# A change to a kernel

A Trainium2 kernel in raw Bass. Each change is traced through the code before it is run; then its result is given, and at the end why.

## The inputs

From the reference program:

~~~python
D_MODEL = 1024
BATCH = 1
SEQ = 256
DEPTH = 2
HEAD_DIM = 64
HEADS_PER_GROUP = 8
DILATION_GROUPS = ((128, 1), (512, 4), (2048, 16))
N_GROUPS = len(DILATION_GROUPS)
N_ATTN_HEADS = N_GROUPS * HEADS_PER_GROUP
QKV_WIDTH = N_ATTN_HEADS * HEAD_DIM
ATTN_OUT = HEADS_PER_GROUP * HEAD_DIM
CONV_WIDTH = D_MODEL
CONV_K = 3
D_FF = ((8 * D_MODEL // 3) + 127) // 128 * 128
IN_WIDTH = 3 * QKV_WIDTH + 3 * CONV_WIDTH + 2 * D_MODEL
NUM_BUCKETS = 32
MAX_DISTANCE = 2048
BLOCK = 128
N_SUB = 3
EPS = 1e-6
NEG_INF = -1e30
MLSTM_INNER = 2 * D_MODEL
MLSTM_HEADS = 4
MLSTM_HEAD_DIM = MLSTM_INNER // MLSTM_HEADS
MLSTM_CONV = 4
QKV_BLOCK = 4
MLSTM_CHUNK = 128
S5_GROUP = 16
S5_GROUPS = D_MODEL // S5_GROUP
S5_STATE = 64
S5_CHUNK = 128
DT_MIN = 0.001
DT_MAX = 0.1
D_FF_2 = 2816
N_EXPERTS = 8
TOP_K = 2
N_EVEN = (DEPTH + 1) // 2
N_ODD = DEPTH // 2
DEEPNORM_ALPHA = (2 * DEPTH) ** 0.25
DEEPNORM_BETA = (8 * DEPTH) ** -0.25
LN_EPS = 1e-5
_drawn_inputs = setup_inputs
def setup_inputs(seed=0):
    out = dict(first_inputs(seed))
    for name, value in second_inputs(seed + 1).items():
        if name != "x":
            out[name + "_2"] = value
    return out
def setup_inputs(seed=0):
    import zlib
    import numpy as np
    out = dict(_drawn_inputs(seed))
    spreads = {}
    factors = {'ada_b_2': 3.736,
     'ln_mix_g_2': 3.49,
     'ln_mix_b_2': 3.45,
     'ln_ffn_g_2': 3.708,
     'ln_ffn_b_2': 3.578,
     'mlstm_conv_b_2': 8.0,
     'mlstm_norm_w_2': 8.0,
     'mlstm_skip_2': 8.0,
     's5_lambda_re_2': 64.0,
     's5_lambda_im_2': 64.0,
     's5_b_re_2': 64.0,
     's5_b_im_2': 62.944,
     's5_c_re_2': 41.848,
     's5_c_im_2': 59.536,
     's5_log_dt_2': 60.096,
     's5_b_glu_2': 8.0}
    for name, (base, spread) in spreads.items():
        noise = np.random.default_rng([zlib.crc32(name.encode()), seed]).standard_normal(out[name].shape)
        drawn = base * np.exp(spread * noise) if base else spread * noise
        out[name] = __import__('jax').numpy.asarray(drawn.astype(out[name].dtype))
    for name, factor in factors.items():
        out[name] = (out[name] * factor).astype(out[name].dtype)
    return out
~~~

## The kernel

This version passes the check below. Parts that the changes do not touch are left out, as marked.

~~~python
from contextlib import ExitStack
import numpy as np
import concourse.bass as bass
from concourse import mybir
F32 = mybir.dt.float32
U32 = mybir.dt.uint32
I32 = mybir.dt.int32
ALU = mybir.AluOpType
ACT = mybir.ActivationFunctionType
AX = mybir.AxisListType.X
P = 128
D = 1024
S = 256
DEPTH = 2
DT = D // P
TT = S // P
# ... lines 17 to 25 left out
MT = 16
# ... lines 27 to 52 left out
class Linear:
    def __init__(self, chunks, groups, width, source, adas=0, head=0, order=None, fast=None, odd=0, **also):
        self.chunks, self.groups, self.width, self.source = chunks, groups, width, source
        self.adas, self.also, self.head = adas, also, head
        self.full, self.free = [0] * BANKS, [0] * BANKS
        self.at = []
        self.fast, self.fasts, self.odd = fast, 0 if fast is None else chunks - fast, odd
        self.pairs, self.depth = groups // 2, width // P // groups // 2
        for j in range(chunks):
            row = []
            if fast is not None and j >= fast:
                for b, many in zip(TRIOS[(j - fast) % len(TRIOS)], (3, 2, 1)):
# ... lines 65 to 78 left out
        self.order = [("main", 0)] * head + [(kind, n) for j in range(max(chunks, adas))
                                             for kind, n, many in (("ada", j, adas), ("main", j + head, chunks)) if n < many]
        if order:
            seen = {"main": 0, "ada": 0}
            self.order = []
            for c in order:
                kind = "main" if c == "m" else "ada"
                self.order.append((kind, seen[kind]))
                seen[kind] += 1
        self.main_at = {n: pos for pos, (kind, n) in enumerate(self.order) if kind == "main"}
        both = bool(chunks and adas)
        self.rounds = (min(chunks - head, adas) if both else max(chunks, adas)) // SLOTS if fast is None else 0
        self.step = 2 if both else 1
    def counts(self):
        c = {"chunk": self.chunks + self.adas, "of " + self.source: self.chunks, **self.also}
# ... lines 94 to 101 left out
class Rounds:
    def __init__(self, rounds, chunks, depth, source):
        self.rounds, self.depth, self.source = rounds, depth, source
        self.edges = [depth * sum(chunks[:c]) * P for c in range(len(chunks) + 1)]
        self.per_full, self.per_free = [0] * LIN, [0] * LIN
        self.at, n = [], 0
        for groups in chunks:
# ... lines 109 to 129 left out
class Made:
    def __init__(self, chunks):
        self.chunks = chunks
    def counts(self):
        return {"chunk": self.chunks, "free0": 4, "full0": 4, "free2": 4, "full2": 4}
# ... lines 135 to 142 left out
def stages():
    up_rms = lambda src, order: Linear(11, 4, 32 * P, src, order.count("a"), 1, order, 1, biased=2,
                                       token_sums=4, silu=10, mid=10, mid_sums=11)
    down = lambda src: Linear(4, 2, 44 * P, src)
    down_fast = lambda src: Linear(4, 2, 44 * P, src, 2, 0, "mamamm", 0, 1, x_tile=DT)
# ... lines 148 to 152 left out
    prologue = {
        "load_x": with_(uses(b0=1, b1=1, b2=1, b3=1), cond_in=16, cond_set=1, x_tile=DT),
        "bias_rows": uses(b4=1),
        "ada0": Linear(0, 4, 32 * P, "none", adas=4),
    }
    layer = {
        "norm0": norm, "up0": up_rms("up", "mmmammammammamm"), "down0": down_fast("down"),
        "norm1": norm,
        "qk": Linear(6, 4, 32 * P, "w_qk", 2, 1, "mmammamm", 1, biased=4, token_sums=4),
        "v": Linear(3, 4, 32 * P, "w_v", 2, 0, "mamam", 0),
        "logits0": logits,
        "ccch": Linear(4, 4, 32 * P, "w_ccch", 2, 0, "mamamm", 0, 1, u_set=4),
        "logits1": logits,
        "cb": Linear(2, 4, 32 * P, "w_cb"),
        "logits2": with_(logits, maxima=1),
        "gate_a": Linear(2, 4, 32 * P, "w_gates", 2), "mix0": mix,
        "gate_b": Linear(2, 4, 32 * P, "w_gates", gate_c=1), "mix1": mix,
        "weigh": with_(uses(b4=1), weighted=1), "mix2": with_(mix, **uses(b6=1, b7=1)),
        "conv_out": Linear(2, 4, 32 * P, "w_conv_out"),
        "combine": with_(uses(b4=1, b5=1), shares=2, mixed=MIX),
        "attn_out": Linear(1, 8, 32 * P, "w_attn_out", merged=DT),
        "wo": Linear(2, 4, 32 * P, "w_o"), "cond": {"cond_in": 16, "cond_set": 1},
        "norm2": norm, "up2": up_rms("up", "mmmmmammmammm"), "down2": down_fast("down"),
    }
# ... lines 177 to 183 stand in the diff
        "gates": with_(uses(b4=1), gate_rows=1, gate_size=1, gate_logs=1, rows=1),
        "vtok": Linear(1, 8, 16 * P, "m_v_again"),
        "rows_t": with_(uses(b4=1, b5=1, b6=1), floor=1, decays=1),
        "scores": uses(b0=1, b1=1, b2=1, b3=1),
        "numer": with_(uses(b0=2, b1=2, b2=2, b3=2, b7=1), mvar=MH, mroot=MH, mscale=MH),
        "h_t": with_(uses(b4=2, b5=2, b6=2, b7=2), mh=MT),
        "m_out": Linear(4, 2, 32 * P, "m_out", 3, order="mamamam"), "ln0": ln_fused,
        "up3": Linear(11, 4, 32 * P, "up_3", 11, order="ma" * 11, fast=1, token_sums=4, silu=10, mid=10), "down3": down("down_3"),
# ... lines 192 to 196 left out
        "glu": Linear(4, 4, 32 * P, "glu"), "ln2": with_(ln_fused, x_last=1),
        "router": with_(uses(b4=3, b5=1), top=1, ratio=1, gate=1, picked=1),
# ... lines 199 to 227 left out
        self.name, self.what, self.rep = name, plan.stage[name], rep
        self.base, self.period = plan.base[name], plan.period[name]
    def of(self, signal, k=0, i=0, per=0):
        n = self.base.get(signal, 0) + k
        for reg, step in ((self.rep, self.period.get(signal, 0)), (i, per)):
            if isinstance(reg, int):
                n = n + reg * step
            elif step:
                n = reg * step + n
        return n
# ... lines 238 to 248 left out
def walk(p, loop, main=None, ada=None):
# ... lines 250 to 252 left out
    for pos, (kind, n) in enumerate(lin.order):
        if pos in looped:
            if pos == lin.head:
                for i in loop(lin.rounds):
                    for q, (kind, n) in enumerate(lin.order[pos:pos + span]):
# ... lines 258 to 266 left out
def at(i, step, k):
    return i * step + k if not isinstance(i, int) else i * step + k
# ... lines 269 to 275 left out
    def count(self, but=0):
# ... lines 277 to 302 left out
def build(nc, dram, out, periods):
    plan = Plan()
    with ExitStack() as ctx:
# ... lines 306 to 313 left out
        work = sb("work", [P, 112 * S])
# ... lines 315 to 343 left out
        class Fast:
            def __init__(self, sums_at, stride, tokens_at, parts_at, both_at=0, both_stride=4 * S):
                self.sums_at, self.stride, self.parts_at, self.both_at = sums_at, stride, parts_at, both_at
                self.tokens_at, self.both_stride = tokens_at, both_stride
            def weight_sum(self, lin, parity, q):
                n = lin.pairs * lin.depth * P
                c = self.sums_at + parity * self.stride + q * n
                return work[:, c:c + n]
            def token_sum(self, depth, q):
                c = self.tokens_at + q * depth * P
                return work[:, c:c + depth * P].rearrange("p (k s) -> p k s", s=P)
            def parts(self, pairs, parity):
                c = self.parts_at + parity * 4 * pairs * P
                return work[:, c:c + 4 * pairs * P].rearrange("p (n g s) -> p n g s", n=4, g=pairs)
            def both(self, parity):
                c = self.both_at + parity * self.both_stride
                return work[:, c:c + 4 * S].rearrange("p (g t s) -> p g t s", g=2, t=2)
# ... lines 361 to 366 stand in the diff
                w = ring[:, slot, 0:lin.width].rearrange("p (b i n c) -> p b i n c", b=2, i=4, n=2)
                return w[:, 0, :, 0, :], w[:, 1, :, 0, :], w[:, 0, :, 1, :], w[:, 1, :, 1, :]
            if lin.groups == 4:
                w = ring[:, slot, 0:lin.width].rearrange("p (m b c) -> p m b c", m=4, b=2)
                return w[:, 0:2, 0, :], w[:, 0:2, 1, :], w[:, 2:4, 0, :], w[:, 2:4, 1, :]
            w = ring[:, slot, 0:lin.width].rearrange("p (m i b c) -> p m i b c", m=2, b=2, c=P)
# ... lines 373 to 400 left out
        xm, zs, xc = tiles(0, MT), tiles(16, MT), tiles(32, MT)
# ... lines 402 to 455 left out
        signal = {k: sem(k.replace(" ", "_")) for k in sorted(plan.total)
                  if k != "chunk" and not k.startswith("of ")}
        bank_free = [signal[f"free{b}"] for b in range(BANKS)]
# ... lines 459 to 472 left out
        dve_done = sem("dve_done")
        pool_done = sem("pool_done")
        block = ctx.enter_context(nc.Block())
        def place(name, rep=0):
            return Place(plan, name, rep)
        def reads(p, b, k=0, i=0, per=0):
            return p.of(f"free{b}", k + 1, i, per)
        def products(p, b, k=0, i=0, per=0):
            return p.of(f"full{b}", k + 1, i, per)
        def last_ada(p):
            return p.slot(p.what.order.index(("ada", p.what.adas - 1)))
        def group_end(p, j, m, i, where):
            if m == p.what.groups - 1:
                return chunk_done[where[0]], where[1] + 2
            b, k, _ = p.what.at[j][m]
            return bank_full[b], products(p, b, k, i, 0 if isinstance(i, int) else p.what.per_full[b])
        def round_end(p, c, m, i, after=0):
            n, b, k, _ = p.what.at[c][m]
# ... lines 491 to 498 left out
        def _(sp):
# ... lines 500 to 551 left out
        def _(pe):
# ... lines 553 to 575 left out
            def fast_chunk(p, j, where, area, block, sums_set=None, block_set=None):
                lin, n = p.what, j - p.what.fast
                slot = chunk_landed(where)
                (x_b, _, x_free), (y_b, _, y_free), (z_b, _, z_free) = lin.at[j]
# ... lines 580 to 597 left out
                pe.wait_ge(bank_free[x_b], reads(p, x_b, x_free))
                product(lin, x_b, tile_of(0, 0), first_block(0), True).then_inc(bank_full[x_b], 1)
# ... lines 600 to 604 left out
                product(lin, x_b, sum_of(1), tokens(1), False).then_inc(bank_full[x_b], 1)
# ... lines 606 to 610 left out
                product(lin, x_b, tile_of(1, 0), tokens(2), False).then_inc(bank_full[x_b], 1)
# ... lines 612 to 616 left out
                product(lin, x_b, tile_of(1, 1), tokens(3), False).then_inc(chunk_done[slot], 1)
            def linear(p, moving, ready=None, after=None, reads_k=None, rms_of=None, between=None, fast=None):
                lin = p.what
                depth = lin.width // P // lin.groups
                def chunk(j, i, where):
                    if lin.fast is not None and j >= lin.fast:
                        fast_chunk(p, j, where, *fast)
                        return
                    slot = chunk_landed(where)
                    for m in range(lin.groups):
                        b, _, k_free = lin.at[j][m]
                        pe.wait_ge(bank_free[b], reads(p, b, k_free, i, 0 if isinstance(i, int) else lin.per_free[b]))
                        if rms_of and j < lin.head:
                            for k in range(DT):
                                if m == 0:
                                    pe.wait_ge(signal["raw"], rms_of.of("raw", k + 1))
                                mm = pe.matmul(psum[:, b * 512:b * 512 + S + 1],
                                               ring[:, slot, (m * DT + k) * P:(m * DT + k + 1) * P], raw[:, k, :],
                                               start=(k == 0), stop=(k == DT - 1))
                            close(mm, p, j, m, slot)
                            if m == 0:
                                norm(rms_of)
                            continue
                        for k in range(depth):
                            if ready and j == lin.head and m == 0:
                                pe.wait_ge(signal["h"], ready.of("h", k + 1))
                            if reads_k and j == 0 and m == 0:
                                pe.wait_ge(*reads_k(k))
                            w = ring[:, slot, (m * depth + k) * P:(m * depth + k + 1) * P]
                            mm = pe.matmul(half(b), w, moving(k, j * lin.groups + m),
                                           start=(k == 0), stop=(k == depth - 1))
                        close(mm, p, j, m, slot)
                        if between and (j, m) in between:
                            between[j, m]()
                    if after and j in after:
                        after[j]()
                walk(p, loop, chunk)
# ... lines 654 to 659 left out
            def idle_products(p, many):
                pe.wait_ge(bank_free[7], reads(p, 7))
                for _ in range(many):
# ... lines 663 to 692 left out
            def ffn(up, down, area, ready=None, after=None, rms_of=None):
                first = up.what.fast
                mid_set = lambda n: (signal["mid"], up.of("mid", max(n - first, 0) + 1))
                linear(up, lambda k, n: h[:, k, :], ready, rms_of=rms_of,
                       fast=(area, h_block, lambda k: (signal["token_sums"], up.of("token_sums", k)),
                             (lambda k, i: (signal["h"], ready.of("h", 4 * k + i + 1))) if ready else None))
                linear(down, lambda k, n: mid[:, k, :], after=after,
                       reads_k=(lambda k: mid_set(k // 2)) if down.what.fast is None else None,
                       fast=(downs, lambda k, t: lambda i: mid[:, 2 * i + k, half_of_tokens[t]],
                             lambda k: (signal["mid_sums"], up.of("mid_sums", up.what.also["mid_sums"])),
                             lambda k, i: mid_set(i)))
            h_block = lambda k, t: lambda i: h[:, 4 * k + i, half_of_tokens[t]]
            def logits(p, g):
                for pair in range(HG // 2):
                    f = g * HG // 2 + pair
                    heads = [(LIN + n % LIN, slice(n % 2 * HD, n % 2 * HD + HD)) for n in (2 * pair, 2 * pair + 1)]
                    for b, _ in heads:
# ... lines 710 to 770 left out
            with pe.Fori(0, DEPTH) as l:
                on = lambda name: place(name, l)
                ffn(on("up0"), on("down0"), ups, on("norm0"), rms_of=on("norm0"))
                linear(on("qk"), lambda k, n: h[:, k, :], on("norm1"), rms_of=on("norm1"),
                       fast=(mixer, h_block, lambda k: (signal["token_sums"], on("qk").of("token_sums", k)),
                             lambda k, i: (signal["h"], on("norm1").of("h", 4 * k + i + 1))))
                linear(on("v"), None, fast=(mixer, h_block))
# ... lines 778 to 780 left out
                linear(on("ccch"), None, fast=(mixer, h_block))
                logits(on("logits1"), 1)
                linear(on("cb"), lambda k, n: h[:, k, :])
                logits(on("logits2"), 2)
                linear(on("gate_a"), lambda k, n: h[:, k, :])
                mix(on("mix0"), 0, on("logits0"))
                linear(on("gate_b"), lambda k, n: h[:, k, :])
                mix(on("mix1"), 1, on("logits1"))
                weigh(on("weigh"))
                mix(on("mix2"), 2, on("logits2"))
                linear(on("conv_out"), lambda k, n: conv_t[:, k, :],
                       between={(0, 0): lambda: spread(on("combine"), on("weigh"))})
                linear(on("attn_out"), lambda k, n: o_t[:, k, :],
                       reads_k=lambda k: (signal["mixed"], on("combine").of("mixed", k + 1)))
# ... lines 795 to 801 stand in the diff
            linear(place("k"), lambda k, n: xc[:, n, :])
            linear(place("vT"), lambda k, n: xm[:, n, :])
            p = place("gates")
            pe.wait_ge(mgate_in, 48)
            pe.wait_ge(bank_free[4], reads(p, 4))
            for b in range(LIN):
                pe.wait_ge(bank_free[b], reads(place("vT"), b))
# ... lines 809 to 825 left out
            for t in range(TT):
                for b in range(LIN):
                    m = t * LIN + b
                    pe.wait_ge(bank_free[b], reads(p, b, t))
                    for n in range(4):
                        f = 4 * b + n
                        mm = pe.matmul(bank(b)[:, n * P:(n + 1) * P], xm[:, f, t * P:(t + 1) * P],
# ... lines 833 to 908 left out
            linear(place("m_out"), lambda k, n: mh[:, k, :], reads_k=lambda k: (signal["mh"], place("h_t").of("mh", k + 1)))
# ... lines 910 to 998 left out
            linear(place("glu"), lambda k, n: h[:, k, :],
# ... lines 1000 to 1045 left out
            def up_rounds(p, gp, width):
                lin = p.what
                columns = ((0, P // 2), (P // 2, P)) if width <= NARROW else ((0, P),)
                with pe.Fori(0, lin.rounds) as i:
                    for c, members in enumerate(lin.at):
                        slot = chunk_landed(p.slot(c, i))
                        for m, (n, b, _, k_free) in enumerate(members):
# ... lines 1053 to 1065 left out
            def expert(e, width):
# ... lines 1067 to 1088 left out
                for b in range(LIN):
                    if b not in [bank_of for _, bank_of, _, _ in late] or b < lists:
                        pe.wait_ge(bank_free[b], reads(p, b))
                for side in range(2):
                    for part, (first, last) in enumerate(zip(down.edges, down.edges[1:])):
                        slot = chunk_landed(p.slot(side * down.parts + part))
                        if side == 0 and part == down.parts - 1:
                            for _, b, _, _ in late:
# ... lines 1097 to 1135 left out
        def _(act):
            steps = Steps(act, periods["act"])
            def evacuate(p, mine, do, dst=None):
                lin = p.what
                def chunk(j, i, where):
                    if lin.fast is not None and j >= lin.fast:
                        return
                    if j < lin.head:
                        for m in range(4):
                            b, _, k = lin.at[j][m]
                            act.wait_ge(bank_free[b], reads(p, b, k) + 1)
                            act.activation(dst[:, m, :], dst[:, m, :], ACT.Identity, bias=cols[:, m:m + 1])\
                                .then_inc(signal["biased"], 1)
                        return
                    for m in mine:
                        b, _, k = lin.at[j][m]
                        act.wait_ge(*group_end(p, j, m, i, where))
                        do(j, m, i, half(b)).then_inc(bank_free[b], 1)
                walk(p, loop_on(act), chunk)
            def parts_out(p, j, area, spent, between=None):
                lin, n = p.what, j - p.what.fast
                (x_b, x_full, _), (y_b, y_full, _), _ = lin.at[j]
                parts = area.parts(lin.pairs, (j + lin.odd) % 2)
                x_now, y_now = (two_columns(bank(b), lin.pairs) for b in (x_b, y_b))
                if spent:
                    act.wait_ge(*spent)
                act.wait_ge(bank_full[x_b], products(p, x_b, x_full))
                act.activation(parts[:, 0], x_now, ACT.Copy).then_inc(signal["copies"], 1)
                act.wait_ge(bank_full[x_b], products(p, x_b, x_full + 1))
                act.activation(parts[:, 1], x_now, ACT.Copy).then_inc(signal["copies"], 1)
                if between:
                    between()
                act.wait_ge(bank_full[y_b], products(p, y_b, y_full))
                act.activation(parts[:, 3], y_now, ACT.Copy).then_inc(signal["copies"], 1)
                act.wait_ge(bank_full[x_b], products(p, x_b, x_full + 2))
                act.activation(parts[:, 2], x_now, ACT.Copy).then_inc(signal["copies"], 1)
            def corner_out(p, j, out):
                x_b = p.what.at[j][0][0]
                slot, use = main_slot(p, j)
                act.wait_ge(chunk_done[slot], use + 2)
                act.activation(out, two_columns(bank(x_b), 2), ACT.Copy).then_inc(bank_free[x_b], 1)
            def twice_before(p, j, prev=None):
                if j - 2 >= p.what.fast:
                    return added(p, j - 2)
                return added(prev, prev.what.chunks - 2 + j) if prev else None
            def added(p, j):
                b, _, k = p.what.at[j][1]
                return bank_free[b], reads(p, b, k) + 1
            def gated_fast(p, buf, area):
                lin = p.what
                def silu(j):
                    x_b, _, k = lin.at[j][0]
                    act.wait_ge(*added(p, j))
                    act.wait_ge(bank_free[x_b], reads(p, x_b, k) + 1)
                    gates = area.both(j % 2)[:, 0]
                    act.activation(gates, gates, ACT.Silu).then_inc(signal["silu"], 1)
                def chunk(j, i, where):
                    if j < lin.fast:
                        gated_chunk(p, ACT.Silu, buf, j, i, where)
                        return
                    n = j - lin.fast
                    parts_out(p, j, area, twice_before(p, j))
# ... lines 1198 to 1201 left out
                    corner_out(p, j, area.both(j % 2)[:, :, 1, 0:P])
                walk(p, loop_on(act), chunk)
                silu(lin.chunks - 1)
# ... lines 1205 to 1210 left out
            def down_fast(p, up, after):
# ... lines 1212 to 1214 left out
                for j in range(p.what.chunks):
                    spent = twice_before(p, j, up) if j < 2 else (signal["x_tile"], p.of("x_tile", 2 * j - 2))
                    parts_out(p, j, downs, spent, (lambda: squares(j)) if j else None)
            def gated_chunk(p, func, buf, j, i, where):
                lin = p.what
                for m in (0, 2):
                    b, _, k = lin.at[j][m]
                    if j < lin.head:
                        act.wait_ge(bank_free[b], reads(p, b, k) + 1)
                        act.activation(buf[:, m // 2, :], buf[:, m // 2, :], func, bias=cols[:, m:m + 1])\
                            .then_inc(signal["biased"], 1)
# ... lines 1226 to 1229 left out
            def gated(p, func, buf, bias_col=None):
                lin = p.what
                def chunk(j, i, where):
                    for m in (0, 2):
                        b, _, k = lin.at[j][m]
                        if j < lin.head:
                            act.wait_ge(bank_free[b], reads(p, b, k) + 1)
                            act.activation(buf[:, m // 2, :], buf[:, m // 2, :], func, bias=cols[:, m:m + 1])\
                                .then_inc(signal["biased"], 1)
# ... lines 1239 to 1246 left out
            def norm(p, squared=0):
# ... lines 1248 to 1250 left out
                if p.name == "final_norm":
# ... lines 1252 to 1280 left out
            def mix(p):
                for n in range(1, HG, 2):
                    b = n % LIN
                    act.wait_ge(bank_full[b], products(p, b, n // LIN))
                    act.activation(prob_t[:, n, :], bank(b)[:, 0:3 * P], ACT.Copy).then_inc(bank_free[b], 1)
# ... lines 1286 to 1292 left out
            for l in steps.loop("layer", DEPTH):
# ... lines 1294 to 1299 left out
                evacuate(p, (0, 2), lambda j, m, i, ps: act.activation(qk[:, 4 * j + m, :], ps, ACT.Copy), qk)
                for j in range(p.what.fast, p.what.chunks):
                    parts_out(p, j, mixer, twice_before(p, j))
                    corner_out(p, j, qk[:, 4 * j + 2:4 * j + 4, 0:P])
                p = on("v")
                for j in range(p.what.chunks):
                    parts_out(p, j, mixer, twice_before(p, j, on("qk")))
                    corner_out(p, j, vtok[:, 0, j * 512 + S:(j + 1) * 512].rearrange("p (g s) -> p g s", g=2))
                p = on("ccch")
                for j in range(p.what.chunks):
                    parts_out(p, j, mixer, twice_before(p, j, on("v")))
                    if j > 1:
                        act.wait_ge(signal["u_set"], p.of("u_set", j - 1))
                    corner_out(p, j, mixer.both((j + 1) % 2)[:, :, 1, 0:P])
# ... lines 1314 to 1319 left out
                evacuate(on("gate_b"), range(4), lambda j, m, i, ps:
                         act.activation(sig_a[:, 4 * j + m, :], ps, ACT.Sigmoid))
# ... lines 1322 to 1324 left out
                for b in (4, 5):
                    act.wait_ge(bank_full[b], products(p, b))
                    act.activation(share[:, 2 * (b - 4):2 * (b - 4) + 2, :], bank(b), ACT.Copy).then_inc(signal["shares"], 1)
                for b in (4, 5):
                    act.wait_ge(signal["shares"], p.of("shares", b - 3))
                    act.sem_inc(bank_free[b], 1)
                p = on("cond")
                act.wait_ge(signal["cond_in"], p.of("cond_in", 16))
                act.activation(cond[:, :], cond[:, :], ACT.Silu).then_inc(signal["cond_set"], 1)
                norm(on("norm2"))
# ... lines 1335 to 1342 stand in the diff
                    act.wait_ge(signal["conv"], p.of("conv", f + 1))
                    e = act.activation(xc[:, f, :], xc[:, f, :], ACT.Silu, bias=vcol("mlstm_conv_b_2", f))
                    if f == MT - 1:
                        e.then_inc(signal["xc"], 1)
            p = place("z")
            for j in range(4):
                for m in range(4):
                    b = p.what.at[j][m][0]
                    act.wait_ge(*group_end(p, j, m, 0, p.slot(p.what.order.index(("main", j)))))
# ... lines 1352 to 1356 left out
            for name, dst in (("q", mq), ("k", mk), ("vT", mvt)):
                evacuate(place(name), range(0, 16, 2), lambda j, m, i, ps:
                         act.activation(dst[:, m, :], ps, ACT.Copy))
            p = place("gates")
            act.wait_ge(bank_full[4], products(p, 4))
            for k, lo in ((4, 64), (5, 96), (6, 32)):
                e = act.activation(row(k), psum[lo:lo + MH, 4 * 512:4 * 512 + S], ACT.Copy)
# ... lines 1364 to 1369 left out
            for t in range(TT):
                for b in (0, 2):
                    act.wait_ge(*group_end(p, 0, t * LIN + b, 0, p.slot(0)))
                    act.activation(mv[:, t, b * 512:(b + 1) * 512], bank(b), ACT.Copy).then_inc(bank_free[b], 1)
# ... lines 1374 to 1411 left out
            def magnitudes():
                slot, use = place("down3").slot(place("down3").what.chunks - 1)
                act.wait_ge(chunk_done[slot], use + 2)
                act.activation(mags, s5s[:, 24, :].unsqueeze(2).to_broadcast([P, ST, NB]), ACT.Copy)\
                    .then_inc(signal["s5_waves"], 1)
            def kernels_in():
# ... lines 1418 to 1421 left out
                act.activation(lags, ones[:, 0:1].to_broadcast([P, ST * P]), ACT.Copy, scale=0.0).then_inc(act_done, steps.one())
# ... lines 1423 to 1425 left out
                for b in (4, 7):
                    act.wait_ge(bank_full[b], products(kp, b))
                    first = 16 if b == 7 else 0
                    for j in range(SB):
                        for q in range(4):
                            e = act.activation(lags[32 * j:32 * j + 32, first + q:first + 16:4, 32 * j:P],
                                               bank(b)[32 * q:32 * q + 32, :].rearrange("p (f c) -> p f c", f=4)[:, :, 0:P - 32 * j],
                                               ACT.Copy)
# ... lines 1434 to 1436 left out
            def inputs_in(g):
# ... lines 1438 to 1442 left out
                act.activation(ring[:, slot, (g % 4) * 1024:(g % 4 + 1) * 1024], psum[:, b * 512:b * 512 + 1024],
                               ACT.Copy).then_inc(bank_free[b], 1)
# ... lines 1445 to 1454 left out
            for half_of in range(2):
                f = slice(4 * half_of, 4 * half_of + 4)
                act.wait_ge(signal["h"], place("ln1").of("h", 4 * half_of + 4))
                for j, q in us_act[half_of]:
                    act.activation(us[32 * j:32 * j + 32, f, q, :], by_step[32 * q:32 * q + 32, f, :, j],
                                   ACT.Copy).then_inc(signal["us_act"], 1)
# ... lines 1461 to 1474 left out
            for part, i in gelu_moves[:6]:
                act.activation(*gelu_move(part, i), ACT.Copy).then_inc(act_done, steps.one())
# ... lines 1477 to 1480 left out
            for j in range(4):
                for m in (0, 2):
                    b, _, k = p.what.at[j][m]
# ... lines 1484 to 1490 left out
            act.wait_ge(signal["top"], p.of("top", 1))
            act.activation(small[:, 128:130], small[:, 128:130], ACT.Exp).then_inc(signal["ratio"], 1)
            p = place("tokens")
            for b in range(LIN):
                act.wait_ge(bank_full[b], products(p, b))
                act.activation(h_tok[:, b // 2, (b % 2) * 512:(b % 2 + 1) * 512], bank(b), ACT.Copy).then_inc(bank_free[b], 1)
            for e in steps.loop("expert", NE):
                p = place("gather", e)
                for f in range(0, DT, 2):
                    b = LIN + f % LIN
                    act.wait_ge(bank_full[b], products(p, b, f // LIN))
                    act.activation(h[:, f, :], half(b), ACT.Copy).then_inc(bank_free[b], 1)
                p = place("upE", e)
                lin = p.what
                with act.Fori(0, lin.rounds // 2) as i:
                    for c, members in enumerate(lin.at):
                        for m, (n, b, _, k) in enumerate(members):
# ... lines 1508 to 1510 left out
                for side in range(2):
                    slot, use = p.slot((side + 1) * p.what.parts - 1)
                    act.wait_ge(chunk_done[slot], use + 2)
                    act.activation(y_pos[:, 1, side * 512:(side + 1) * 512], bank(2 * side + 1),
                                   ACT.Copy).then_inc(bank_free[2 * side + 1], 1)
            layer_norm(place("ln3"))
            p = place("store")
            for b in (1, 3):
                act.wait_ge(bank_full[b], products(p, b))
                act.activation(y_tok[:, b // 2, (b % 2) * 512:(b % 2 + 1) * 512], bank(b), ACT.Copy)\
                    .then_inc(y_set_act, 1)
        @block.vector
        def _(dve):
# ... lines 1524 to 1526 left out
            def loop(p):
                return lambda times: steps.loop(f"{p.name} chunks", times)
            def ada_sums(p, first=0):
                def chunk(n, i, where):
                    slot, use = where
                    dve.wait_ge(chunk_in[slot], use * 16 + 16)
                    for m in range(4):
                        c = first + 4 * n + m
                        col = ada_acc[:, c:c + 1] if isinstance(i, int) else ada_acc[:, bass.ds(i * 12 + c, 1)]
                        w = ring[:, slot, m * D:(m + 1) * D]
                        e = dve.scalar_tensor_tensor(w, w, 1.0, cond[:, :], ALU.mult, ALU.mult, accum_out=col)
                        if m < 3:
                            e.then_inc(dve_done, steps.one())
                    e.then_inc(chunk_done[slot], 1)
                return chunk
# ... lines 1542 to 1554 left out
            def evacuated(p, mine, do, dst=None, normalise=None, first_sums=None, other_sums=None):
                lin = p.what
                def chunk(j, i, where):
                    if j < lin.head:
                        for m in range(4):
                            raw_out(p, m, dst[:, m, :]).then_inc(bank_free[lin.at[j][m][0]], 1)
                            if m == 0:
                                normalise()
                            elif m == 2 and first_sums:
                                first_sums()
                        if other_sums:
                            other_sums()
                        return
                    for m in mine:
                        dve.wait_ge(*group_end(p, j, m, i, where))
                        do(j, m, i, half(lin.at[j][m][0])).then_inc(bank_free[lin.at[j][m][0]], 1)
                return chunk
            def evacuate(p, mine, do, sums=None, dst=None, normalise=None):
                walk(p, loop(p), evacuated(p, mine, do, dst, normalise), sums)
            def gated_chunk(p, buf, dst, j, i, where, normalise=None, first_sums=None, other_sums=None):
                lin = p.what
                if j < lin.head:
                    for m in range(4):
# ... lines 1578 to 1587 left out
                        dve.wait_ge(signal["biased"], p.of("biased", m // 2 + 1))
# ... lines 1589 to 1593 left out
                for m in (1, 3):
                    b, _, k = lin.at[j][m]
# ... lines 1596 to 1607 left out
            def first_two_sums(p, j, where, area, before=None):
                n, (slot, use) = j - p.what.fast, where
# ... lines 1610 to 1616 left out
            def other_two_sums(p, j, where, area):
                n, (slot, use) = j - p.what.fast, where
# ... lines 1619 to 1628 left out
            def first_token_sums(p, np, area):
                b11, b12, b21, b22, t1, t2, t3, t4 = token_operands(area)
                dve.wait_ge(signal["h"], np.of("h", DT))
                dve.tensor_tensor(t1, b12, b11, ALU.subtract).then_inc(signal["token_sums"], 1)
                dve.wait_ge(signal["token_sums"], p.of("token_sums", 1))
                dve.tensor_tensor(t2, b22, t1, ALU.subtract).then_inc(signal["token_sums"], 1)
            def other_token_sums(p, np, area):
                b11, b12, b21, b22, t1, t2, t3, t4 = token_operands(area)
                dve.tensor_tensor(t3, b22, b12, ALU.subtract).then_inc(signal["token_sums"], 1)
                dve.wait_ge(signal["token_sums"], p.of("token_sums", 2))
                dve.tensor_tensor(t4, b21, t2, ALU.subtract).then_inc(signal["token_sums"], 1)
            def token_sums(p, np, area):
# ... lines 1641 to 1652 left out
            def first_quadrant(p, j, area, pairs, out11=None):
                lin, n = p.what, j - p.what.fast
                z_b, z_full, _ = lin.at[j][2]
                parts = area.parts(pairs, (j + lin.odd) % 2)
                dve.wait_ge(signal["copies"], p.of("copies", 4 * n + 1))
                dve.wait_ge(bank_full[z_b], products(p, z_b, z_full))
                dve.tensor_tensor(parts[:, 0] if out11 is None else out11, parts[:, 0], two_columns(bank(z_b), pairs),
                                  ALU.add).then_inc(bank_free[z_b], 1)
            def quadrants(p, j, area, out12, out22):
                lin, n = p.what, j - p.what.fast
                _, (y_b, y_full, _), _ = lin.at[j]
                parts = area.parts(2, (j + lin.odd) % 2)
                dve.wait_ge(signal["copies"], p.of("copies", 4 * n + 4))
                dve.tensor_tensor(out22, parts[:, 2], parts[:, 3], ALU.add).then_inc(dve_done, steps.one())
                dve.wait_ge(bank_full[y_b], products(p, y_b, y_full + 1))
                dve.tensor_tensor(out12, parts[:, 1], two_columns(bank(y_b), 2), ALU.add).then_inc(bank_free[y_b], 1)
            def both_quadrants(p, j, area):
                both = area.both((j + p.what.odd) % 2)
                quadrants(p, j, area, both[:, :, 0, P:S], both[:, :, 1, P:S])
            def both_first(p, area):
                return lambda j: first_quadrant(p, j, area, 2, area.both((j + p.what.odd) % 2)[:, :, 0, 0:P])
            def first_weight_sums(p, area, prev):
                weight_sums(p, 0, main_slot(p, 0), area, main_slot(prev, prev.what.chunks - 2))
            def fast_stage(p, area, corner, chunk_end, sums=None, plain=None, np=None, prev=None, then=None):
                lin = p.what
                def twice_before(j):
                    if j - 2 >= lin.fast:
                        return main_slot(p, j - 2)
                    return main_slot(prev, prev.what.chunks - 2 + j) if prev else None
                for pos, (kind, j) in enumerate(lin.order):
                    if kind == "ada":
                        sums(j, 0, p.slot(pos))
                    elif j < lin.head:
                        def first_sums():
                            first_token_sums(p, np, area)
                            first_two_sums(p, 1, main_slot(p, 1), area)
                        def other_sums():
                            other_two_sums(p, 1, main_slot(p, 1), area)
                            other_token_sums(p, np, area)
                        plain(j, 0, p.slot(pos), first_sums, other_sums)
                    elif j == lin.fast - 1:
                        token_sums(p, np, area)
                    elif j > lin.head or not lin.head:
                        if j > lin.fast:
                            corner(j - 1)
                        if j or not prev:
                            weight_sums(p, j, p.slot(pos), area, twice_before(j))
                        if j > lin.fast:
                            chunk_end(j - 1)
                        elif j:
                            plain(j - 1, 0, main_slot(p, j - 1))
                corner(lin.chunks - 1)
                if then:
                    then()
                chunk_end(lin.chunks - 1)
            def gated_fast(p, buf, dst, np, area, sums=None, normalise=None, down=None):
                lin = p.what
                def gate_up(j):
                    n, both = j - lin.fast, area.both(j % 2)
# ... lines 1712 to 1721 left out
                def corner(j):
                    if j > lin.fast + 1:
                        dve.wait_ge(signal["mid"], p.of("mid", j - 1 - lin.fast))
# ... lines 1725 to 1729 left out
                fast_stage(p, area, corner, chunk_end, sums, plain, np,
                           then=(lambda: first_weight_sums(down, downs, p)) if down else None)
                gate_up(lin.chunks - 1)
            def down_fast(p, up, scale, after, sums, before_last):
                lin = p.what
                def chunk_end(j):
                    (x_b, _, x_free), (y_b, y_full, y_free), (z_b, z_full, z_free) = lin.at[j]
                    parts = downs.parts(1, (j + lin.odd) % 2)
                    f = 2 * j
                    if j == lin.chunks - 1:
# ... lines 1740 to 1759 left out
                    dve.scalar_tensor_tensor(x[:, f + 1, 0:P], bank(x_b)[:, 0:P], scale[:, f + 1:f + 2], x[:, f + 1, 0:P],
# ... lines 1761 to 1765 left out
                    dve.sem_inc(bank_free[x_b], 1)
                fast_stage(p, downs, lambda j: first_quadrant(p, j, downs, 1), chunk_end, sums, prev=up)
# ... lines 1768 to 1783 left out
            def add_to_x(p, scale, after):
                for j in range(p.what.chunks):
# ... lines 1786 to 1979 left out
            walk(p, loop(p), None, ada_sums(p))
# ... lines 1981 to 1985 left out
            for l in steps.loop("layer", DEPTH):
# ... lines 1987 to 1992 left out
                gated_fast(on("up0"), act2, mid, on("norm0"), ups, ada_sums(on("up0")), norm_mod(on("norm0")), on("down0"))
# ... lines 1994 to 1999 left out
                down_fast(on("down0"), on("up0"), gate_cols, on("norm1"), ada_sums(on("down0")), shift_1)
                def qk_end(j):
                    top, bottom = qk[:, 4 * j:4 * j + 2, :], qk[:, 4 * j + 2:4 * j + 4, :]
                    quadrants(on("qk"), j, mixer, top[:, :, P:S], bottom[:, :, P:S])
                fast_stage(on("qk"), mixer,
                           lambda j: first_quadrant(on("qk"), j, mixer, 2, qk[:, 4 * j:4 * j + 2, 0:P]), qk_end, ada_sums(on("qk")),
                           lambda j, i, where, *sums_between: evacuated(on("qk"), (1, 3), None, qk, norm_mod(on("norm1")),
                                                                        *sums_between)(j, i, where),
# ... lines 2008 to 2011 left out
                def v_end(j):
                    quadrants(on("v"), j, mixer, v_part(j, 1, 0), v_part(j, 1, 1))
                fast_stage(on("v"), mixer, lambda j: first_quadrant(on("v"), j, mixer, 2, v_part(j, 0, 0)), v_end, ada_sums(on("v"), 8), prev=on("qk"),
                           then=lambda: first_weight_sums(on("ccch"), mixer, on("v")))
                logits(on("logits0"), 0)
                def conv_input(j):
                    (x_b, _, x_free), (y_b, _, y_free), _ = on("ccch").what.at[j]
                    both = mixer.both((j + 1) % 2)
                    dve.wait_ge(bank_free[x_b], reads(on("ccch"), x_b, x_free) + 1)
# ... lines 2021 to 2030 left out
                fast_stage(on("ccch"), mixer, ccch_corner, ccch_end, ada_sums(on("ccch"), 16), prev=on("v"))
# ... lines 2032 to 2037 left out
                sums = ada_sums(gp)
# ... lines 2039 to 2083 left out
                gated_fast(on("up2"), act2, mid, on("norm2"), ups, ada_sums(on("up2")), norm_mod(on("norm2")), on("down2"))
# ... lines 2085 to 2088 left out
                    prepare_shift()
                down_fast(on("down2"), on("up2"), gate_cols, place("norm0", at(l, 1, 1)), ada_sums(on("down2")), shift_3)
            p = place("final_norm")
            x_complete(p)
            take_second(place("mod3"), 0, 2 * DT)
            mean_square(p, 5, EPS)
            def normalise_x():
# ... lines 2096 to 2103 stand in the diff
            for part in range(4):
                tiles_of = range(4 * part, 4 * part + 4)
                for f in tiles_of:
                    dve.tensor_scalar(xc[:, f, :], xm[:, f, :], vcol("mlstm_conv_w_2", (MC - 1) * MT + f),
                                      None, ALU.mult).then_inc(dve_done, steps.one())
                dve.wait_ge(dve_done, steps.count())
                for lag in range(1, MC):
                    for f in tiles_of:
                        e = dve.scalar_tensor_tensor(xc[:, f, lag:S], xm[:, f, 0:S - lag],
# ... lines 2113 to 2120 left out
                if part % 2:
                    p = place("z")
                    n = part // 2
                    ada_sums(p)(n, 0, p.slot(p.what.order.index(("ada", n))))
            for name, dst in (("q", mq), ("k", mk), ("vT", mvt)):
                evacuate(place(name), range(1, 16, 2), lambda j, m, i, ps: dve.tensor_copy(dst[:, m, :], ps))
# ... lines 2127 to 2248 left out
            walk(p, loop(p), add_chunk(p, mod1[:, 2 * DT:3 * DT], place("ln0")), ada_sums(p, DT))
# ... lines 2250 to 2257 left out
            gated_fast(place("up3"), act2, mid, place("ln0"), ups_3, ada_sums(place("up3"), 4))
# ... lines 2259 to 2443 left out
            for j in range(4):
                for m in (0, 2):
                    b, _, k = p.what.at[j][m]
# ... lines 2447 to 2465 left out
            top = small[:, 96:112].rearrange("p (t n) -> p t n", t=TT)
# ... lines 2467 to 2474 left out
            for t in range(TT):
                dve.max(top[:, t, :], lg[:, t, :]).then_inc(dve_done, steps.one())
            dve.wait_ge(dve_done, steps.count())
            for t in range(TT):
                dve.max_index(index8[:, t, :], top[:, t, :], lg[:, t, :]).then_inc(dve_done, steps.one())
            dve.wait_ge(dve_done, steps.count())
            dve.tensor_copy(idx, index8[:, :, :]).then_inc(dve_done, steps.one())
            dve.tensor_tensor(small[:, 128:130], top[:, :, 1], top[:, :, 0], ALU.subtract).then_inc(signal["top"], 1)
# ... lines 2483 to 2575 left out
        def _(pool):
# ... lines 2577 to 2701 left out
        "m_xm": by_tile(a["mlstm_w_in_2"][0][:, 0:MT * P], 4),
        "m_z": by_tile(a["mlstm_w_in_2"][0][:, MT * P:], 4),
# ... lines 2704 to 2743 left out
~~~

## The check

Each version is built for the chip and then run in the instruction-level simulator with its race detector on. The run must end, and the outputs must be finite and agree with the reference within bounds. A version can fail by a data race, a semaphore race, a deadlock, NaN or inf, wrong values, a read of memory that it has not written, or a refusal by the build. The simulator fills memory that was never written with NaN and refuses most reads of bytes that still belong to an earlier tile.

## Change 1, to the kernel above

~~~diff
--- before.py
+++ after.py
@@ -177,7 +177,7 @@
     second = {
         "final_norm": with_(norm, scaled=0, h=0),
         "mod3": {"h": DT},
-        "xm": Linear(4, 4, 32 * P, "m_xm", 4, 1, biased=4), "z": Linear(4, 4, 32 * P, "m_z", 2, order="mmamma"),
+        "xm": Linear(4, 4, 32 * P, "m_xm", 4, 1, "mmamaama", 1, biased=4, token_sums=4), "z": Linear(4, 4, 32 * P, "m_z", 2, order="mmamma"),
         "mconv": {"conv": MT, "xc": 1},
         "q": Linear(1, 16, 16 * P, "m_q"), "k": Linear(1, 16, 16 * P, "m_k"),
         "vT": Linear(1, 16, 16 * P, "m_v"),
@@ -361,6 +361,7 @@
         ups = Fast(69 * S, 33 * P, 24 * S, 102 * S, 54 * S)
         downs = Fast(69 * S, 33 * P, 32 * S, 102 * S, 54 * S)
         mixer = Fast(48 * S, 40 * S, 80 * S, 60 * S, 68 * S, 32 * S)
+        second_xm = Fast(72 * S, 12 * S, 96 * S, 104 * S)
         ups_3 = Fast(64 * S, 24 * P, 32 * S, 88 * S, 54 * S)
         def weight_blocks(lin, slot):
             if lin.source == "w_v":
@@ -795,7 +796,9 @@
                 linear(on("wo"), lambda k, n: merged[:, k, :],
                        reads_k=lambda k: (signal["merged"], on("attn_out").of("merged", k + 1)))
                 ffn(on("up2"), on("down2"), ups, on("norm2"), rms_of=on("norm2"))
-            linear(place("xm"), lambda k, n: h[:, k, :], place("mod3"), rms_of=place("final_norm"))
+            linear(place("xm"), lambda k, n: h[:, k, :], place("mod3"), rms_of=place("final_norm"),
+                   fast=(second_xm, h_block, lambda k: (signal["token_sums"], place("xm").of("token_sums", k)),
+                         lambda k, i: (signal["h"], place("mod3").of("h", 4 * k + i + 1))))
             linear(place("z"), lambda k, n: h[:, k, :])
             pe.wait_ge(signal["xc"], place("mconv").of("xc", 1))
             linear(place("q"), lambda k, n: xc[:, n, :])
@@ -1335,8 +1338,11 @@
                 gated_fast(on("up2"), act2, ups)
                 down_fast(on("down2"), on("up2"), place("norm0", at(l, 1, 1)))
             norm(place("final_norm"), DT - 2)
-            evacuate(place("xm"), (0, 2), lambda j, m, i, ps:
-                     act.activation(xm[:, at(i, 12, 4 * j + m), :], ps, ACT.Copy), xm)
+            p = place("xm")
+            evacuate(p, (0, 2), None, xm)
+            for j in range(p.what.fast, p.what.chunks):
+                parts_out(p, j, second_xm, twice_before(p, j))
+                corner_out(p, j, xm[:, 4 * j + 2:4 * j + 4, 0:P])
             def conv_out_act(part):
                 p = place("mconv")
                 for f in range(4 * part, 4 * part + 4):
@@ -2096,8 +2102,15 @@
                 norm(p, x, vcol("final_g", 0, DT))
                 modulate(0, DT)
             rest = VEC["ada_b_2"] + 2 * DT
-            evacuate(place("xm"), (1, 3), lambda j, m, i, ps:
-                     dve.tensor_copy(xm[:, at(i, 12, 4 * j + m), :], ps), ada_sums(place("xm")), xm, normalise_x)
+            def xm_end(j):
+                top, bottom = xm[:, 4 * j:4 * j + 2, :], xm[:, 4 * j + 2:4 * j + 4, :]
+                quadrants(place("xm"), j, second_xm, top[:, :, P:S], bottom[:, :, P:S])
+            fast_stage(place("xm"), second_xm,
+                       lambda j: first_quadrant(place("xm"), j, second_xm, 2, xm[:, 4 * j:4 * j + 2, 0:P]), xm_end,
+                       ada_sums(place("xm")),
+                       lambda j, i, where, *sums_between: evacuated(place("xm"), (1, 3), None, xm, normalise_x,
+                                                                    *sums_between)(j, i, where),
+                       place("mod3"))
             ada_next(place("xm"), (mod_next[:, 2 * DT:4 * DT], vec[:, rest:rest + 2 * DT], 2 * DT))
             take_second(place("z"), 2 * DT, 4 * DT)
             scale_x()
~~~

### Trace

1. Hunks, in order.
 - Plan: `xm` becomes `Linear(4, 4, 32 * P, "m_xm", 4, 1, "mmamaama", 1, biased=4, token_sums=4)`, so one head chunk and three fast chunks.
 - `second_xm = Fast(72 * S, 12 * S, 96 * S, 104 * S)`: scratch inside `work`.
 - PE: `linear` for xm gets `fast=`, with waits on `token_sums` and `h`.
 - ACT: the evacuations become a bias pass plus `parts_out` and `corner_out` for j = 1..3.
 - DVE: `evacuate` becomes `fast_stage` with `xm_end`, with `np` = mod3.

2. Order string. "mmamaama" has m at positions 0, 1, 3, 6 and a at 2, 4, 5, 7, which gives four mains and four adas as the constructor declares. `rounds` is 0 when `fast` is set, so every `i` is an integer. `ada_sums` then takes columns 0..15 through `c = first + 4 * n + m`. The counts agree.

3. Scratch layout. groups 4 and width 32P give `pairs` = 2 and `depth` = 32//4//2 = 4. One weight sum is 2\*4\*128 = 1024 = 4S columns. Are there three or four sums per parity? In `mixer`, sums start at 48S and parts at 60S; the second parity starts at 88S and the second `both` at 100S, so three sums fit. Here parity 0 is 72S..84S and parity 1 is 84S..96S. Token sums are 4 \* 512 columns = 8S, so 96S..104S. Parts are 2 \* 4S, so 104S..112S. `work` is 112S wide, so the end is exact and nothing overlaps. `both_at` defaults to 0, but neither `corner_out` nor `xm_end` calls `both`.

4. Earlier users of 72S..112S. `downs` has sums at 69S..102S (n = 11P, three sums, two parities) and parts at 102S..106S. Can DVE write new sums while PE still reads old ones? The first new sums come after `raw_out` at m == 2 of the head, which evacuates PE products queued behind all of down2; the Trainium skill's TensorE page says matmuls complete in program order. Can ACT overwrite parts that DVE of down2 still reads? `parts_out` for j = 1 and 2 has `spent` None, yet waits `bank_full[x_b]`. PE issues that product after its wait on `h`, which DVE raises in `modulate` after down2. That orders both. Some other names placed in this range are in lines left out (373 to 455).

5. Weight layout. The plain product reads `ring[:, slot, (m * depth + k) * P:...]` with depth 8. `weight_blocks` for four groups views the same bytes as `(m b c)`, with b the half of K and c four tiles. `by_tile(..., 4)` stays as before, so the view matches what plain `linear` used.

6. DVE `fast_stage` by hand. Position 0 (j = 0 < head) calls `plain` with five arguments; the lambda passes `first_sums` and `other_sums` into `evacuated`. At m == 0 `normalise_x` runs, with `p` still final_norm, and `modulate(0, DT)` supplies h. At m == 2 `first_token_sums` waits `np.of("h", DT)`; mod3 declares `h: DT`, and final_norm has h = 0, so naming mod3 is right.
 j = 1 is skipped, because its sums were made in the head. j = 2: `corner(1)`, sums 2, `chunk_end(1)`. j = 3: `corner(2)`, sums 3, `chunk_end(2)`. Then `corner(3)` and `chunk_end(3)`.

7. Could this order deadlock? The old `at(i, 12, ...)` suggests three slots, one round covering three chunks. Under that reading position 6 reuses the slot of position 3, main chunk 2. DVE waits there in sums 3 for the landing. PE finishes chunk 2 with sums 2, already made, and ACT copies; ACT's `parts_out(2)` has no `spent` wait. `chunk_end(1)` has freed chunk 1's y bank before the adas. At j = 3, `spent` is `added(p, 1)`, raised by that same `chunk_end(1)`. The last ada at position 7 needs the slot of the ada at position 4, which DVE itself has consumed. No cycle appears.

8. Output coverage. For j, `first_quadrant` writes xm rows 4j..4j+1, columns 0:P; `quadrants` writes the same rows P:S and rows 4j+2..4j+3 P:S; `corner_out` writes rows 4j+2..4j+3 0:P. j = 1..3 covers tiles 4..15 once, and the head covers 0..3. ACT reads PSUM through 4-byte copies and DVE adds one PSUM input with one SBUF input, which is legal.

9. The convolution reads xm on DVE. Are DVE's own last writes complete? The second-last increments `dve_done`, the last only `bank_free[y_b]`. Part 0's `dve.wait_ge(dve_done, steps.count())` waits on later DVE work before tiles 12..15 are read, and the Trainium skill calls this queue strict FIFO.
 ACT's side: tiles 0..3 are biased, and corners 1 and 2 are written, before ACT's last copies, which `quadrants(3)` awaits. `corner_out(3)` for tiles 14 and 15 is issued after those copies and raises only `bank_free[x_b]`. No printed DVE line waits for it. The removed code also printed none for ACT's tiles 12 and 14 of the last chunk, and no removed line held such a wait. The bodies of `ada_next`, `take_second` and `scale_x`, called between, are left out, so the ordering cannot be settled here. `take_second(place("z"), ...)` takes a place whose bases the plan recomputes.

10. PE reads xm in vT after its wait on `xc`. ACT raises that behind `corner_out(3)` and behind all DVE conv increments, so that read is ordered. `z` reuses banks through `reads`, and `corner_out`, `quadrants` and `first_quadrant` supply the frees for x, y and z as in qk.

11. Values: the recombination stays in fp32 and copies the qk pattern, so only rounding shifts, with a small chance of moving a router choice.

12. Forecast: it probably passes. Scratch, layout, counters and slot order all fit. The riskiest new access is ACT's write of tiles 14 and 15 against the convolution's read; no printed line closes it, and its ordering rests on the helpers between, which this change leaves alone. A data race there is the leading alternative; a deadlock or wrong values rank lower.

Verdict before the run: it passes the check (chance of passing: 66 in 100).

### Result

The version failed with a data race.

~~~text
RaceCondition: Single-core race (core 0)
READ(work) without proper synchronization with prior op WRITE(work) which is Activation instruction #715, but this READ is only synchronized with Activation instructions through #714.
Prior Instruction I-10763 : ACT Activation wait:S[chunk_done1]>=53 out=[dt.float32@work_set+3584:[[28672, 128], [256, 2], [1, 128]]] in=[dt.float32@psum_set+3072:[[4096, 128], [1, 256]], 0, 1, 0] func=ActivationFunctionType.Copy  update:S[free6]++1
Current Instruction I-14613 : DVE TensorScalarPtr out=[dt.float32@work_set+11776:[[28672, 128], [1, 256]]] in=[dt.float32@work_set+3584:[[28672, 128], [1, 256]], dt.float32@vec_set+470:[[632, 128], [1, 1]]] op0=AluOpType.mult reverse0=False op1=AluOpType.bypass reverse1=False apply_transpose=False is_tensor_scalar_addr=False is_scalar_tensor_tensor=False is_tensor_tensor_scan=False negate_second_output=False  update:S[dve_done]++1
~~~

## Trying a fix

Step 9 found this fault: ACT #715, writing `work_set+3584` (tiles 14 and 15) and raising `free6`, is `corner_out(3)`; I-14613 is the convolution's first read of tile 14. DVE must wait for that `free6` count before part 3; `place("xm").what.at[3][0]` supplies it.

~~~diff
--- before.py
+++ after.py
@@ -2117,4 +2117,7 @@
             for part in range(4):
                 tiles_of = range(4 * part, 4 * part + 4)
+                if part == 3:
+                    x_b, _, x_free = place("xm").what.at[3][0]
+                    dve.wait_ge(bank_free[x_b], reads(place("xm"), x_b, x_free) + 1)
                 for f in tiles_of:
                     dve.tensor_scalar(xc[:, f, :], xm[:, f, :], vcol("mlstm_conv_w_2", (MC - 1) * MT + f),
~~~

The count is the one raised by `corner_out(3)`, so part 3 starts after tiles 14 and 15 are written. Later raises of `free6` follow PE's own wait for the same count, so no semaphore race should arise. The corner needs nothing that DVE does after `fast_stage`, so no cycle appears. Tiles 12 and 13 were already read without complaint. The remaining risk is a later fault, in left-out lines or in values, that this race hid. Chance of passing: 83 in 100.

The patched version passed the check.

The run confirms that a wait on the corner's own `free6` count removes the race; the patched version was not run on a chip. It cures the fault. The wait also holds back tiles 12 and 13, which the corner does not write, so "must wait for that `free6` count before part 3" is too strong: just before the read of tile 14 would do. The split of work stays whole. That later raises of `free6` follow PE's own wait rests on left-out lines.

## Why change 1 failed

A wait on a count that an ACT compute instruction raises covers that instruction and the earlier compute instructions on ACT, not the next one; code and message show it. In `quadrants` for j = 3, DVE's last wait on ACT is `copies` at 4 \* 2 + 4 = 12, raised before the corner. Earlier corners precede ACT copies that DVE awaits.

A chip can be harmed: the Trainium skill's architecture page says engines run independently and unsynchronised access to the same memory is a real hazard. How often the three parts of convolution before that read would hide the fault was not measured.

The trace in hindsight. Step 9 stated the unordered pair and then set it aside because "The removed code also printed none for ACT's tiles 12 and 14", and step 12 let helpers "which this change leaves alone" carry the ordering. That unchanged helpers would cover a new write and a new increment was assumed. The message shows that they do not: the read is ordered only behind ACT #714, so the claim of step 12 that "its ordering rests on the helpers between" is false. What ordered ACT's old write of tile 14 is not printed, so it was no evidence for the new one.

The printed code pointed the other way. `conv_input` for `ccch`, on DVE, waits for `bank_free[x_b]` at `reads(...) + 1`, and `silu` makes the same wait before `gates`. `xm_end` has no counterpart: in `quadrants` the wait on `copies` falls one ACT instruction short, and the later wait on `bank_full[y_b]` is for a PE product. The pair stated in step 9 should have set the forecast to a data race.

The scratch arithmetic of step 3 and the order of step 7 hold in the patched version, which passed with both unchanged.

To carry over. When a plain evacuation is replaced by one split between engines, take the last write of each engine and find, before another engine's first read, a wait on that write's own increment or on one raised by a later compute instruction or drain of the same engine, made directly or through another engine. A wait on the instruction just before it does not cover it.
